# A change to a kernel

A Trainium2 kernel in raw Bass. Each change is traced through the code before it is run; then its result is given, and at the end why.

## The inputs

From the reference program:

~~~python
D_MODEL = 1024
BATCH = 1
SEQ = 2048
DEPTH = 2
GRID_W = 64
CTX_LEN = 256
N_EVEN = (DEPTH + 1) // 2
N_ODD = DEPTH // 2
EPS = 1e-6
GLA_HEADS = 4
GLA_DK = 64
GLA_DV = 128
GLA_GATE_RANK = 16
GLA_TAU = 16.0
GLA_CHUNK = 64
MLA_HEADS = 4
MLA_Q_RANK = 256
MLA_KV_RANK = 128
MLA_NOPE = 128
MLA_ROPE = 64
MLA_V = 128
ROPE_BASE = 10000.0
Q_BLOCK = 128
FOURIER_GROUPS = 4
FOURIER_GW = D_MODEL // FOURIER_GROUPS
D_FF = 2816
N_EXPERTS = 8
TOP_K = 2
D_FF_EXPERT = 3584
IN_SPLITS = (GLA_HEADS * GLA_DK, GLA_HEADS * GLA_DK, GLA_HEADS * GLA_DV, GLA_GATE_RANK, GLA_GATE_RANK,
             GLA_HEADS * GLA_DV, MLA_Q_RANK, MLA_KV_RANK, MLA_ROPE)
D_IN = (2 * GLA_HEADS * GLA_DK + 2 * GLA_HEADS * GLA_DV + 2 * GLA_GATE_RANK
        + MLA_Q_RANK + MLA_KV_RANK + MLA_ROPE)
MIX_WIDTH = GLA_HEADS * GLA_DV + MLA_HEADS * MLA_V
kernel_name = "hybrid_gla_mla_fnet_moe_dit"
~~~

The reference program's inputs, by name, type and shape:

~~~text
x: float32 [1, 2048, 1024]
c: float32 [1, 1024]
ctx: float32 [1, 256, 1024]
c_ctx: float32 [1024]
w_mod: float32 [2, 1024, 6144]
b_mod: float32 [2, 6144]
g_mix_pre: float32 [2, 1024]
g_mix_post: float32 [2, 1024]
g_ffn_pre: float32 [2, 1024]
g_ffn_post: float32 [2, 1024]
e_w_in: float32 [1, 1024, 2016]
e_w_gate_f: float32 [1, 16, 256]
e_b_gate_f: float32 [1, 256]
e_w_gate_b: float32 [1, 16, 256]
e_b_gate_b: float32 [1, 256]
e_gla_norm: float32 [1, 128]
e_q_norm: float32 [1, 256]
e_w_uq: float32 [1, 256, 768]
e_kv_norm: float32 [1, 128]
e_w_ukv: float32 [1, 128, 1024]
e_w_o: float32 [1, 1024, 1024]
e_w1: float32 [1, 1024, 2816]
e_w3: float32 [1, 1024, 2816]
e_w2: float32 [1, 2816, 1024]
o_w_o: float32 [1, 1024, 1024]
o_w_router: float32 [1, 1024, 8]
o_w1: float32 [1, 8, 1024, 3584]
o_w3: float32 [1, 8, 1024, 3584]
o_w2: float32 [1, 8, 3584, 1024]
~~~

## The kernel

This version passes the check below. Parts that the changes do not touch are left out, as marked.

~~~python
from contextlib import ExitStack
import numpy as np
import concourse.bass as bass
from concourse import mybir
F32 = mybir.dt.float32
U32 = mybir.dt.uint32
I32 = mybir.dt.int32
ALU = mybir.AluOpType
ACT = mybir.ActivationFunctionType
AXX = mybir.AxisListType.X
P = 128
BANK = 512
# ... lines 13 to 16 left out
NT = SEQ // P
# ... lines 18 to 21 left out
DK, DV = 64, 128
# ... lines 23 to 41 left out
    def sbuf(self, name, shape, dt=F32):
        return self.ctx.enter_context(self.nc.sbuf_tensor(f"{self.name}_{name}", shape, dt))
# ... lines 44 to 53 left out
def enter(nc, cc, w_mod, b_mod, g_mix_pre, g_ffn_pre, g_mix_post, g_ffn_post, src, w, dst, ident_d, cols_d, gate_d):
# ... lines 55 to 58 left out
    NCH = 6 * KD
# ... lines 60 to 377 left out
def dense(nc, mix_d, mix_gain, w_o, x0_d, gate0, cols, w1, w3, w2, gate1, x1_d, x2_d, ident_d, HX, clear):
# ... lines 379 to 396 left out
    with ExitStack() as ctx:
# ... lines 398 to 465 left out
        def mix(eng, ops, p, r):
# ... lines 467 to 476 left out
            ops.tensor_tensor(M4, M7, M4, ALU.subtract).then_inc(y_whole, 1)
# ... lines 478 to 766 left out
        def _(dve):
# ... lines 768 to 797 left out
            def token_sum(p, q):
# ... lines 799 to 809 left out
                nc.vector.tensor_tensor(out, left, right, ALU.subtract).then_inc(t_made, 1)
            def combine(u):
# ... lines 812 to 852 left out
                nc.vector.tensor_tensor(T[:, 2], T[:, 2], PS[:, 3, 0:HB], ALU.subtract).then_inc(comb, 1)
# ... lines 854 to 927 left out
        def _(pool):
            pool.memset(ZERO[:, :], 0.0).then_inc(zero_set, 1)
            pool.wait_ge(zero_set, 1)
            def weight_sums(u):
# ... lines 932 to 938 left out
                nc.gpsimd.tensor_tensor(SM[w][:, 0], A11, A21, ALU.subtract).then_inc(w_sums, 1)
# ... lines 940 to 942 left out
                nc.gpsimd.tensor_tensor(SM[w][:, 1], A21, A11, ALU.subtract).then_inc(w_sums, 1)
                pool.wait_ge(w_sums, SUMS * u + S2)
                nc.gpsimd.tensor_tensor(SM[w][:, 2], A12, SM[w][:, 1], ALU.subtract).then_inc(w_sums, 1)
            def right_sums(n):
# ... lines 947 to 950 left out
                nc.gpsimd.tensor_tensor(WT[0], B12, B11, ALU.subtract).then_inc(w2_sums, 1)
                pool.wait_ge(w2_sums, RSUMS * nth_sums(n) + 1)
                nc.gpsimd.tensor_tensor(B12, B22, B12, ALU.subtract).then_inc(w2_sums, 1)
                nc.gpsimd.tensor_tensor(WT[1], B22, WT[0], ALU.subtract).then_inc(w2_sums, 1)
                pool.wait_ge(w2_sums, RSUMS * nth_sums(n) + 3)
                nc.gpsimd.tensor_tensor(WT[2], WT[1], B21, ALU.subtract).then_inc(w2_sums, 1)
            def left_sums(n):
# ... lines 958 to 962 left out
                nc.gpsimd.tensor_tensor(SA[:, 1], AV[:, 0, 0], AV[:, 0, 1], ALU.subtract).then_inc(a_sums, 1)
# ... lines 964 to 966 left out
                nc.gpsimd.tensor_tensor(SA[:, 0], AV[:, 0, 1], AV[:, 0, 0], ALU.subtract).then_inc(a_sums, 1)
                made(3)
                nc.gpsimd.tensor_tensor(SA[:, 2], AV[:, 1, 0], SA[:, 0], ALU.subtract).then_inc(a_sums, 1)
# ... lines 970 to 987 left out
def mla(nc, proj_d, q_norm, kv_norm, rope_tok, w_uqT, w_uq_rope, w_ukT, w_ukv, rope_feat, ident_d, mix_d, w2_d, wt_d):
# ... lines 989 to 996 left out
    NCH, NG = len(chunks), len(groups)
# ... lines 998 to 1006 left out
    with ExitStack() as ctx:
# ... lines 1008 to 1121 left out
        def _(pool):
            for i in range(PIECES):
# ... lines 1124 to 1128 left out
                nc.gpsimd.tensor_tensor(BT[:, s, 0], B12, B11, ALU.subtract).then_inc(bt_made, 1)
                nc.gpsimd.tensor_tensor(BT[:, s, 2], B22, B12, ALU.subtract).then_inc(bt_made, 1)
                pool.wait_ge(bt_made, 4 * i + 1)
                nc.gpsimd.tensor_tensor(BT[:, s, 1], B22, BT[:, s, 0], ALU.subtract).then_inc(bt_made, 1)
                pool.wait_ge(bt_made, 4 * i + 3)
                nc.gpsimd.tensor_tensor(BT[:, s, 3], BT[:, s, 1], B21, ALU.subtract).then_inc(bt_made, 1)
        @block.tensor
        def _(pe):
# ... lines 1137 to 1206 left out
            def turn(u, j):
                k = u * NG + j
# ... lines 1209 to 1216 left out
            def weigh(u, a, z):
# ... lines 1218 to 1220 left out
                if first + a == 0:
                    pe.wait_ge(t_out, (2 * p + 2) * NG)
# ... lines 1223 to 1239 left out
            for u in range(NU + 4):
# ... lines 1241 to 1253 left out
                for j in range(2, NG):
# ... lines 1255 to 1322 left out
        def _(dve):
# ... lines 1324 to 1328 left out
                dve.wait_ge(rooted, n + 1)
                nc.vector.reciprocal(norms[:, n, 4:6], norms[:, n, 2:4]).then_inc(inverted, 1)
                if n == 0:
                    dve.wait_ge(rt_in, 16)
                if n >= 2:
                    dve.wait_ge(tr_done, n - 1)
                kr = x[:, KR:KR + ROPE].rearrange("p (a u n) -> p a u n", a=2, u=2)
                sn = RT[:, n, 1].rearrange("p (a u n) -> p a u n", a=2, u=2)
                r1 = R[:, s, 1].rearrange("p (a u n) -> p a u n", a=2, u=2)
                nc.vector.tensor_tensor(R[:, s, 0], x[:, KR:KR + ROPE], RT[:, n, 0], ALU.mult)
                nc.vector.tensor_tensor(r1[:, :, 0], kr[:, :, 1], sn[:, :, 0], ALU.mult)
                nc.vector.tensor_tensor(r1[:, :, 1], kr[:, :, 0], sn[:, :, 1], ALU.mult).then_inc(parts, 1)
                dve.wait_ge(inverted, n + 1)
                nc.vector.tensor_scalar(N[:, s], x[:, 0:QR], norms[:, n, 4:5], None, ALU.mult)
                nc.vector.scalar_tensor_tensor(ckv[:, n], x[:, KV:KV + KVR], norms[:, n, 5:6], G[:, :], ALU.mult, ALU.mult)
                dve.wait_ge(parts, n + 1)
                nc.vector.tensor_tensor(RD[:, s], R[:, s, 0:1].to_broadcast([P, 2, ROPE]), R[:, s, 1:2].to_broadcast([P, 2, ROPE]),
                                        ALU.add).then_inc(ready, 1)
            def take_keys(n):
                if n + 1 < NA:
                    normalise(n + 1)
                dve.wait_ge(out_a, n + 1)
                nc.vector.tensor_copy(ckvT[:, n * P:(n + 1) * P], ps[:, 6 + n % 2, 2 * P:3 * P]).then_inc(out_v, 1)
            def next_keys(b, i):
                if AHEAD + 4 * b + i < NA:
                    take_keys(AHEAD + 4 * b + i)
            def rotate(r):
                b, i = r // 2, r % 2
                tok = slice(b * BANK, (b + 1) * BANK)
                dve.wait_ge(qr_done, r + 1)
                nc.vector.tensor_tensor(QC[:, r % 2], ps[:, 2 + 2 * (r % 2)], RF[:, 0, tok], ALU.mult)
                nc.vector.tensor_tensor(QS[:, r % 2], ps[:, 3 + 2 * (r % 2)], RF[:, 1, tok], ALU.mult).then_inc(qr_part, 1)
                dve.wait_ge(qr_part, r + 1)
                nc.vector.tensor_tensor(QRA[0:ROPE, 2 * i, tok], QC[0:ROPE, r % 2], QS[0:ROPE, r % 2], ALU.add)
                nc.vector.tensor_tensor(QRA[ROPE:P, 2 * i + 1, tok], QC[ROPE:P, r % 2], QS[ROPE:P, r % 2], ALU.add).then_inc(qr_out, 1)
            normalise(0)
            for n in range(AHEAD):
                take_keys(n)
            dve.wait_ge(const_in, 48)
            for b in range(NB):
                rotate(2 * b)
                next_keys(b, 0)
                next_keys(b, 1)
                rotate(2 * b + 1)
                next_keys(b, 2)
                next_keys(b, 3)
            def copy(u, j):
                p = u // 2
                a, z = groups[j]
                dve.wait_ge(t_done, u * NG + j + 1)
                if j == 0 and u % 2 == 0 and p >= 2:
                    dve.wait_ge(pv_done, p - 1)
                nc.vector.tensor_copy(PT[:, p % 2, a:z, u % 2], ps[:, 5 + (u * NG + j) % 2, 0:(z - a) * P].rearrange("p (k n) -> p k n", n=P)).then_inc(t_out, 1)
            def invert(u):
                s = u % 2
                dve.wait_ge(exp_done, (u + 1) * NCH)
                nc.vector.reduce_sum(top[:, s, 2:3], stat[:, s, 1, 0:NCH], AXX).then_inc(sums, 1)
                dve.wait_ge(sums, u + 1)
                nc.vector.reciprocal(INV[:, u:u + 1], top[:, s, 2:3]).then_inc(inv_done, 1)
            for u in range(NU + 1):
                s = u % 2
                if u:
                    copy(u - 1, 0)
                    copy(u - 1, 1)
                    invert(u - 1)
                if u < NU:
                    for c, (a, z) in enumerate(chunks):
                        dve.wait_ge(s_done, u * NCH + c + 1)
                        last = nc.vector.reduce_max(stat[:, s, 0, c:c + 1], ps[:, c, 0:z - a], AXX)
                    last.then_inc(c_max, 1)
                    dve.wait_ge(c_max, u + 1)
                    nc.vector.reduce_max(top[:, s, 0:1], stat[:, s, 0, 0:NCH], AXX).then_inc(h_max, 1)
                    dve.wait_ge(h_max, u + 1)
                    nc.vector.tensor_scalar(top[:, s, 1:2], top[:, s, 0:1], -SCALE, None, ALU.mult).then_inc(neg_max, 1)
                if u:
                    for j in range(2, NG):
                        copy(u - 1, j)
def gla(nc, proj_d, w_gate, b_gate, cum_d, rest_d, mask_d, ident_d, mix_d):
    C = P // 2
    QK = HEADS * DK
# ... lines 1409 to 1415 stand in the diff
    def tile(i, d):
        if d == 0:
            return i
        return NC - 1 - i if i < NC else NA + NC - 1 - i
    def lat(i):
        return max(0, i + 1 - NC)
    place = {}
    for i in range(NA):
        for d in range(2):
            place.setdefault(tile(i, d), len(place))
    by_place = sorted(place, key=lambda t: place[t])
    z_banks = [by_place[g:g + 4] for g in range(0, NA, 4)]
    NZ = len(z_banks)
    last_tiles = [tile(i, d) - NC for i in range(HALF, NA) for d in range(2)]
    with ExitStack() as ctx:
        m = Memory(nc, ctx, "gl")
        X = m.sbuf("x", [P, 2, 2, 2 * QK])
        V = m.sbuf("v", [P, 2, 2, W])
        ZA = m.sbuf("za", [P, NA, 2 * RANK])
        ZT = m.sbuf("zt", [2 * RANK + 1, NA * P])
        WG = m.sbuf("wg", [2 * RANK + 1, HEADS, 2, DK])
        LA = m.sbuf("la", [P, 2, GT, 2 * QK])
        NEG = m.sbuf("neg", [P, GT, 2 * QK])
        ER = m.sbuf("er", [P, 2, 2, 2 * QK])
        EN = m.sbuf("en", [P, 2 * QK])
        ED = m.sbuf("ed", [P, 2, HEADS, 2])
        KT = m.sbuf("kt", [P, HEADS, P])
        QT = m.sbuf("qt", [P, 2, HEADS, P])
        AF = m.sbuf("af", [P, HEADS, P])
        AB = m.sbuf("ab", [P, HEADS, P])
        S = m.sbuf("s", [P, 4, HEADS, DV])
        O = m.sbuf("o", [P, NT, W])
        R = m.sbuf("r", [P, NT, W])
        SQ = m.sbuf("sq", [P, 2, W])
        CUM = m.sbuf("cum", [P, 2, P])
        REST = m.sbuf("rest", [P, 2, P])
        MASK = m.sbuf("mask", [P, 2, HEADS * P], I32)
        ident = m.sbuf("ident", [P, P])
        one = m.sbuf("one", [P, 1])
        eps = m.sbuf("eps", [P, 1])
        stat = m.sbuf("stat", [P, 3, NT, HEADS])
        psU = m.psum("psU", [P, BANK])
        psD = m.psum("psD", [P, BANK])
        psB = m.psum("psB", [P, 2, BANK])
        psT = m.psum("psT", [P, 2, BANK])
        psS = m.psum("psS", [P, 2, BANK])
        first_in, const_in, gates_in, mask_in = (m.sem(n) for n in ("first_in", "const_in", "gates_in", "mask_in"))
        wg_zeroed, zeroed, ones_set = (m.sem(n) for n in ("wg_zeroed", "zeroed", "ones_set"))
        x_in = [m.sem(f"x_in{s}") for s in range(2)]
        v_in = [m.sem(f"v_in{s}") for s in range(2)]
        r_in = [m.sem(f"r_in{g}") for g in range(NT // RB)]
        z_done, z_out, u_done, neg_done, u_out = (m.sem(n) for n in ("z_done", "z_out", "u_done", "neg_done", "u_out"))
        ex_done, ln_done, la_done = (m.sem(n) for n in ("ex_done", "ln_done", "la_done"))
        cum_done, d_done, exp_done, ed_done = (m.sem(n) for n in ("cum_done", "d_done", "exp_done", "ed_done"))
        scaled, k_scaled, kh_done, qk_done, qk_out = (m.sem(n) for n in ("scaled", "k_scaled", "kh_done", "qk_done", "qk_out"))
        at_done, at_out, ds_done, state = (m.sem(n) for n in ("at_done", "at_out", "ds_done", "state"))
        o_done, o_out, silu, squared = (m.sem(n) for n in ("o_done", "o_out", "silu", "squared"))
        rooted, inverted, mixed, stored = (m.sem(n) for n in ("rooted", "inverted", "mixed", "stored"))
        block = ctx.enter_context(nc.Block())
        CUMV = CUM[:, :, :].rearrange("p d n -> p (d n)")
        @block.sync
        def _(sp):
            sp.dma_start(ident[:, :], ident_d).then_inc(first_in, 16)
            sp.dma_start(ZA[:, :, :], proj_d[:, COL_Z:COL_R].rearrange("(t p) n -> p t n", p=P)).then_inc(first_in, 16)
            sp.wait_ge(wg_zeroed, 1)
            for d in range(2):
                sp.dma_start(WG[d * RANK:(d + 1) * RANK, :, d], w_gate[d].rearrange("r (h k) -> r h k", k=DK)).then_inc(gates_in, 16)
                sp.dma_start(WG[2 * RANK:2 * RANK + 1, :, d], b_gate[d].rearrange("r (h k) -> r h k", k=DK)).then_inc(gates_in, 16)
            for d in range(2):
                sp.dma_start(CUM[:, d], cum_d[d]).then_inc(const_in, 16)
                sp.dma_start(REST[:, d], rest_d[d]).then_inc(const_in, 16)
            for i in range(NA):
                if i >= 2:
                    sp.wait_ge(scaled, i - 1)
                    sp.wait_ge(kh_done, i - 1)
                for d in range(2):
                    sp.dma_start(X[:, i % 2, d], rows(proj_d[:, COL_Q:COL_V], tile(i, d))).then_inc(x_in[i % 2], 16)
                if i >= 2:
                    sp.wait_ge(ds_done, i - 1)
                    if lat(i - 2):
                        sp.wait_ge(o_done, lat(i - 2))
                for d in range(2):
                    sp.dma_start(V[:, i % 2, d], rows(proj_d[:, COL_V:COL_Z], tile(i, d))).then_inc(v_in[i % 2], 16)
                if i == 1:
                    sp.dma_start(MASK[:, :, :], mask_d).then_inc(mask_in, 16)
                if NC <= i < HALF:
                    for k in range(2 * (i - NC), 2 * (i - NC) + 2):
                        sp.dma_start(R[:, k], rows(proj_d[:, COL_R:COL_CQ], last_tiles[k] + NC)).then_inc(r_in[k // RB], 16)
            for k, t in enumerate(last_tiles):
                sp.wait_ge(mixed, k + 1)
                sp.dma_start(rows(mix_d[:, 0:W], t), O[:, t]).then_inc(stored, 16)
            sp.wait_ge(stored, 16 * NT)
        @block.tensor
        def _(pe):
            pe.wait_ge(first_in, 32)
            turned = (psT[:, 0], psT[:, 1], psS[:, 0], psS[:, 1], psD)
            for g, tiles in enumerate(z_banks):
                for q, t in enumerate(tiles):
                    last = nc.tensor.transpose(turned[g][0:2 * RANK, q * P:(q + 1) * P], ZA[:, t], ident[:, :])
                last.then_inc(z_done, 1)
            def gates(i):
                pe.wait_ge(z_out, max(place[tile(i, d)] for d in range(2)) // 4 + 1)
                if i:
                    pe.wait_ge(u_out, i)
                for d in range(2):
                    at = place[tile(i, d)] * P
                    last = nc.tensor.matmul(psU[:, :].rearrange("p (h d k) -> p d h k", h=HEADS, d=2)[:, d], ZT[:, at:at + P], WG[:, :, d],
                                            start=True, stop=True)
                last.then_inc(u_done, 1)
            def row_sums(i):
                la = LA[:, i // GT % 2, i % GT].rearrange("p (h d k) -> p d h k", h=HEADS, d=2)
                pe.wait_ge(la_done, i // GT + 1)
# ... lines 1528 to 1536 left out
            def decays(i):
                if i:
                    pe.wait_ge(ed_done, i)
                for h in range(HEADS):
                    for d in range(2):
                        ends = CUM[:, 0, C - 1:P:C] if d == 0 else CUMV[:, P - 1:P + 1]
                        last = nc.tensor.matmul(psD[d * C:(d + 1) * C, 2 * h:2 * h + 2], LA[:, i // GT % 2, i % GT, h * P + d * C:h * P + (d + 1) * C],
# ... lines 1544 to 1583 left out
                pe.wait_ge(state, 2 * i + 2)
                for h in range(HEADS):
                    for d, left in enumerate((AF, AB)):
                        nc.tensor.matmul(psS[:, d, h * DV:(h + 1) * DV], left[:, h], V[:, i % 2, d, h * DV:(h + 1) * DV],
                                         start=h == 0, stop=False, skip_group_check=True)
                for h in range(HEADS):
                    for c in range(2):
                        for d in range(2):
                            r = slice(d * C, (d + 1) * C)
                            before = 2 * i + (c if d == 0 else 1 - c)
                            last = nc.tensor.matmul(psS[c * C:(c + 1) * C, d, h * DV:(h + 1) * DV], QT[r, i % 2, h, c * C:(c + 1) * C],
                                                    S[r, before % 4, h], start=False, stop=True, skip_group_check=True)
                last.then_inc(o_done, 1)
            pe.wait_ge(gates_in, 64)
            pe.wait_ge(ones_set, 1)
            for i in range(EARLY):
                gates(i)
            pe.wait_ge(const_in, 64)
            pe.wait_ge(z_out, NZ)
            row_sums(0)
            decays(0)
            for i in range(NA):
                transposes(i)
                if i + 1 < NA:
                    row_sums(i + 1)
                products(i)
                if i + 1 < NA:
                    decays(i + 1)
                if i + EARLY < NA:
                    gates(i + EARLY)
                inner(i)
        @block.scalar
        def _(act):
            def logs(grp):
                act.wait_ge(u_out, (grp + 1) * GT)
                nc.scalar.activation(LA[:, grp % 2], LA[:, grp % 2], ACT.Exp).then_inc(ex_done, 1)
                act.wait_ge(ex_done, grp + 1)
                nc.scalar.activation(LA[:, grp % 2], LA[:, grp % 2], ACT.Ln, bias=one[:, 0:1]).then_inc(ln_done, 1)
            def exps(i):
                act.wait_ge(cum_done, i + 1)
                if i >= 2:
                    act.wait_ge(ds_done, i - 1)
                    act.wait_ge(scaled, i - 1)
                if i > NC:
                    act.wait_ge(qk_done, lat(i - 1))
                if i:
                    act.wait_ge(k_scaled, i)
                nc.scalar.activation(ER[:, i % 2], psB[:, :], ACT.Exp)
                nc.scalar.activation(EN[:, :], psB[:, 0], ACT.Exp, scale=-1.0).then_inc(exp_done, 1)
            def decay(i):
                act.wait_ge(d_done, i + 1)
                if i >= 2:
                    act.wait_ge(state, 2 * i - 2)
                nc.scalar.activation(ED[:, i % 2].rearrange("p h c -> p (h c)"), psD[:, 0:2 * HEADS], ACT.Exp).then_inc(ed_done, 1)
            def keep(i):
                act.wait_ge(o_done, lat(i))
                for d in range(2):
                    nc.scalar.activation(O[:, tile(i, d) - NC], psS[:, d], ACT.Copy).then_inc(o_out, 1)
            def open_gates(g):
                act.wait_ge(r_in[g], 16 * RB)
                nc.scalar.activation(R[:, g * RB:(g + 1) * RB], R[:, g * RB:(g + 1) * RB], ACT.Silu).then_inc(silu, 1)
            def squares(i):
                for d in range(2):
                    k = 2 * (i - HALF) + d
                    act.wait_ge(o_out, 2 * lat(i) - 1 + d)
                    if k >= 2:
                        act.wait_ge(squared, k - 1)
                    for h in range(HEADS):
                        last = nc.scalar.activation(SQ[:, k % 2, h * DV:(h + 1) * DV], O[:, last_tiles[k], h * DV:(h + 1) * DV], ACT.Square,
                                                    accum_out=stat[:, 0, k, h:h + 1])
                    last.then_inc(squared, 1)
                if (i - HALF) % FS == FS - 1:
                    act.wait_ge(squared, 2 * (i - HALF) + 2)
                    g = slice(2 * (i - HALF + 1 - FS), 2 * (i - HALF + 1))
                    nc.scalar.activation(stat[:, 1, g], stat[:, 0, g], ACT.Sqrt, bias=eps[:, 0:1], scale=1.0 / DV).then_inc(rooted, 1)
            act.wait_ge(ones_set, 1)
            logs(0)
            exps(0)
            decay(0)
            for i in range(NA):
# ... lines 1664 to 1677 stand in the diff
            nc.vector.memset(ZT[2 * RANK:2 * RANK + 1, :], 1.0)
            nc.vector.memset(eps[:, :], EPS)
            nc.vector.memset(one[:, :], 1.0).then_inc(ones_set, 1)
            def gates(i):
                grp, j = i // GT, i % GT
                dve.wait_ge(u_done, i + 1)
                if grp and j == 0:
                    dve.wait_ge(la_done, grp)
                nc.vector.tensor_scalar(NEG[:, j], psU[:, :], 0.0, None, ALU.min).then_inc(neg_done, 1)
                dve.wait_ge(neg_done, i + 1)
                if grp >= 2:
                    dve.wait_ge(d_done, i - 2 * GT + 1)
                nc.vector.scalar_tensor_tensor(LA[:, grp % 2, j], NEG[:, j], 2.0, psU[:, :], ALU.mult, ALU.subtract).then_inc(u_out, 1)
            def log_alpha(grp):
                dve.wait_ge(ln_done, grp + 1)
                nc.vector.tensor_tensor(LA[:, grp % 2], NEG[:, :], LA[:, grp % 2], ALU.subtract).then_inc(la_done, 1)
            def scale(i):
                dve.wait_ge(x_in[i % 2], 32 * (i // 2 + 1))
                dve.wait_ge(exp_done, i + 1)
                for d in range(2):
                    q = X[:, i % 2, d, 0:QK].rearrange("p (h k) -> p h k", k=DK)
                    eq = ER[:, i % 2, 0].rearrange("p (h d k) -> p d h k", h=HEADS, d=2)[:, d]
                    last = nc.vector.scalar_tensor_tensor(eq, q, float(DK) ** -0.5, eq, ALU.mult, ALU.mult)
                last.then_inc(scaled, 1)
            def states(i):
                dve.wait_ge(ds_done, i + 1)
                dve.wait_ge(ed_done, i + 1)
                if i == 0:
                    dve.wait_ge(zeroed, 1)
                for c in range(2):
                    n = 2 * i + c
                    if n:
                        dve.wait_ge(state, n)
                    for h in range(HEADS):
                        last = nc.vector.scalar_tensor_tensor(S[:, (n + 1) % 4, h], S[:, n % 4, h], ED[:, i % 2, h, c:c + 1],
                                                              psS[:, c, h * DV:(h + 1) * DV], ALU.mult, ALU.add)
                    last.then_inc(state, 1)
            def add(i):
                dve.wait_ge(o_done, lat(i))
                for d in range(2):
                    o = O[:, tile(i, d) - NC]
                    nc.vector.tensor_tensor(o, o, psS[:, d], ALU.add).then_inc(o_out, 1)
            def finish(i):
                g = (i - HALF) // FS
                if (i - HALF) % FS == 0:
                    dve.wait_ge(rooted, g + 1)
                    nc.vector.reciprocal(stat[:, 2, 2 * FS * g:2 * FS * (g + 1)], stat[:, 1, 2 * FS * g:2 * FS * (g + 1)]).then_inc(inverted, 1)
                    dve.wait_ge(inverted, g + 1)
                for k in range(2 * (i - HALF), 2 * (i - HALF) + 2):
                    o = O[:, last_tiles[k]]
                    dve.wait_ge(silu, k // RB + 1)
                    for h in range(HEADS):
                        q = slice(h * DV, (h + 1) * DV)
                        last = nc.vector.scalar_tensor_tensor(o[:, q], o[:, q], stat[:, 2, k, h:h + 1], R[:, k, q], ALU.mult, ALU.mult)
                    last.then_inc(mixed, 1)
            for g, tiles in enumerate(z_banks):
                bank = (psT[:, 0], psT[:, 1], psS[:, 0], psS[:, 1], psD)[g]
                dve.wait_ge(z_done, g + 1)
                nc.vector.tensor_copy(ZT[0:2 * RANK, 4 * g * P:(4 * g + len(tiles)) * P], bank[0:2 * RANK, 0:len(tiles) * P]).then_inc(z_out, 1)
                if g == 0:
                    gates(0)
                    gates(1)
            gates(2)
            log_alpha(0)
            for i in range(GT, EARLY):
                gates(i)
            scale(0)
            for i in range(NA):
                if i % GT == 1 and i // GT + 1 < NG:
                    log_alpha(i // GT + 1)
                if i >= NC:
                    dve.wait_ge(qk_done, lat(i))
                    nc.vector.tensor_copy(QT[:, i % 2], psT[:, 0].rearrange("p (h n) -> p h n", h=HEADS))
                    if i > NC:
                        dve.wait_ge(at_done, lat(i) - 1)
                    nc.vector.tensor_copy(KT[:, :, :], psT[:, 1].rearrange("p (h n) -> p h n", h=HEADS)).then_inc(qk_out, 1)
                    dve.wait_ge(at_done, lat(i))
                    if i > NC:
                        dve.wait_ge(o_done, lat(i) - 1)
                    if i == NC:
                        dve.wait_ge(mask_in, 16)
                        dve.wait_ge(zeroed, 1)
                    nc.vector.copy_predicated(AF[:, :, :].rearrange("p h n -> p (h n)"), MASK[:, 0], psT[:, 0])
                    nc.vector.copy_predicated(AB[:, :, :].rearrange("p h n -> p (h n)"), MASK[:, 1], psT[:, 1]).then_inc(at_out, 1)
                states(i)
                if i + 1 < NA:
                    scale(i + 1)
                if i + EARLY < NA:
                    gates(i + EARLY)
                if i >= HALF + 1 + FS:
                    finish(i - 1 - FS)
                if i >= HALF:
                    add(i)
            for i in range(NA - 1 - FS, NA):
                finish(i)
        @block.gpsimd
        def _(pool):
            pool.memset(WG[:, :, :, :], 0.0).then_inc(wg_zeroed, 1)
            pool.memset(AF[:, :, :], 0.0)
            pool.memset(AB[:, :, :], 0.0)
            pool.memset(S[:, 0], 0.0).then_inc(zeroed, 1)
            for i in range(NA):
                pool.wait_ge(x_in[i % 2], 32 * (i // 2 + 1))
                pool.wait_ge(exp_done, i + 1)
                for d in range(2):
                    k = X[:, i % 2, d, QK:2 * QK].rearrange("p (h k) -> p h k", k=DK)
# ... lines 1784 to 1786 left out
                for d in range(2):
                    k = X[:, i % 2, d, QK:2 * QK].rearrange("p (h k) -> p h k", k=DK)
# ... lines 1789 to 1797 left out
def fourier(nc, HX, tw1_d, tw2_d, dft_d, alt_d, wa_d, wb_d, x_d, order_d, gate, cols_mix, cols, w_router, iota_d, tri_d, ones_d, rows_d, level_d, x_out, xs_d,
# ... lines 1799 to 1808 left out
    with ExitStack() as ctx:
# ... lines 1810 to 1857 left out
        psU = m.psum("psU", [P, 2, 2, BANK])
# ... lines 1859 to 1947 left out
        def _(pe):
# ... lines 1949 to 2011 left out
            def minus(o, h):
# ... lines 2013 to 2019 left out
                for g in range(GR):
                    last = nc.tensor.matmul(psU[:, h, 1], AT[:, 2 * g + 1, rs], WA[:, g, hs], start=g == 0, stop=g == GR - 1)
                last.then_inc(v_done, 1)
            def plus(o, h):
                b, t = TILES[o]
                rs, hs = slice(t * P, (t + 1) * P), slice(h * BANK, (h + 1) * BANK)
                for g in range(GR):
                    nc.tensor.matmul(psU[:, h, 0], AT[:, 2 * g, rs], WP[:, g, hs], start=g == 0, stop=False)
                nc.tensor.matmul(psU[:, h, 0], AL[:, rs], WM[:, hs], start=False, stop=True).then_inc(u_done, 1)
# ... lines 2029 to 2104 left out
            nc.tensor.matmul(psU[:, 0, 0, 0:NE], ONE[:, :], MS[:, NT], start=True, stop=True).then_inc(total_done, 1)
            ranks(8)
            pe.wait_ge(reached, 1)
            for q in range(2 * NS):
                last = nc.tensor.matmul(psU[0:1, 1, 0, q * (NE + 1):(q + 1) * (NE + 1)], LV[0:LEVELS, 1 + q:2 + q], REACH[0:LEVELS, :],
# ... lines 2110 to 2112 left out
            nc.tensor.transpose(psU[0:SEGS, 0, 1, 0:1], PRE, ident[0:1, 0:1])
            nc.tensor.transpose(psU[0:SEGS, 0, 1, 1:2], DIF[:, :], ident[0:1, 0:1]).then_inc(turned, 1)
            pe.wait_ge(past_set, 1)
            for q, left in enumerate((EDGE[:, 1:2], LV[0:SEGS, 1 + 2 * NS:2 + 2 * NS], LV[0:SEGS, 2 + 2 * NS:3 + 2 * NS])):
                last = nc.tensor.matmul(psU[0:1, 1, 1, q * LIST:(q + 1) * LIST], left, PAST[:, :], start=True, stop=True)
            last.then_inc(list_done, 1)
        @block.scalar
        def _(act):
# ... lines 2121 to 2133 left out
            def minus(o):
                for h in range(2):
# ... lines 2136 to 2138 left out
                    nc.scalar.activation(VS[:, h], psU[:, h, 1], ACT.Copy).then_inc(v_out, 1)
# ... lines 2140 to 2201 left out
        def _(dve):
# ... lines 2203 to 2215 left out
            def folds(q):
# ... lines 2217 to 2221 left out
                then(nc.vector.tensor_tensor(h2, h0, h2, ALU.subtract))
# ... lines 2223 to 2225 left out
                then(nc.vector.tensor_tensor(h3, h1, h3, ALU.subtract))
# ... lines 2227 to 2229 left out
                then(nc.vector.tensor_tensor(e, e, h0, ALU.subtract))
# ... lines 2231 to 2233 left out
                then(nc.vector.tensor_tensor(h1[:, hi], h1[:, lo], h1[:, hi], ALU.subtract))
                settled(0)
                then(nc.vector.tensor_tensor(h1[:, lo], h2[:, hi], h3[:, hi], ALU.subtract))
# ... lines 2237 to 2266 left out
            def combine(o, h):
# ... lines 2268 to 2271 left out
                for n in range(i, FIRST[o + 1]):
# ... lines 2273 to 2276 left out
                    last = nc.vector.tensor_tensor(Y[n % YD][:, hs], psU[:, h, 0], VS[:, h], ALU.subtract if n == i else ALU.add)
# ... lines 2278 to 2383 left out
            nc.vector.tensor_tensor(GG[:, 0], TOP[:, :, 1], TOP[:, :, 0], ALU.subtract).then_inc(gap_made, 1)
            dve.wait_ge(total_done, 1)
            nc.vector.scalar_tensor_tensor(REACH[0:LEVELS, 0:NE], psU[0:LEVELS, 0, 0, 0:NE], LV[0:LEVELS, 0:1], IOS[0:LEVELS, :],
# ... lines 2387 to 2390 left out
            SEG, TAKEN = (psU[0:1, 1, 0, q * SEGS:(q + 1) * SEGS].rearrange("a (t e) -> a t e", t=NS) for q in range(2))
# ... lines 2392 to 2403 left out
            nc.vector.tensor_tensor(DIF[:, :], COD[:, 1:], COD[:, 0:SEGS], ALU.subtract).then_inc(edges_set, 1)
# ... lines 2405 to 2407 left out
            settle(nc.vector.tensor_copy(EDGE[:, :], psU[0:SEGS, 0, 1, 0:2]))
            nc.vector.tensor_scalar(PAST[:, :], LV[0:SEGS, 3 + 2 * NS:3 + 2 * NS + LIST], EDGE[:, 0:1], None, ALU.is_ge).then_inc(past_set, 1)
            dve.wait_ge(list_done, 1)
            first_row, expert, halves = (psU[0:1, 1, 1, q * LIST:(q + 1) * LIST] for q in range(3))
# ... lines 2412 to 2518 left out
def experts(nc, xs_d, cols, ident_d, w1, w3, w2, wt, CT, GG, GK, ys_d, x_d, LAND, land_in):
# ... lines 2520 to 2529 left out
    with ExitStack() as ctx:
# ... lines 2531 to 2683 left out
        def _(pool):
            def weight_sums(u, s, w, pairs):
# ... lines 2686 to 2689 left out
                nc.gpsimd.tensor_tensor(SM[:, w, 0], A11, A21, ALU.subtract).then_inc(sums["s3"], 1)
# ... lines 2691 to 2693 left out
                nc.gpsimd.tensor_tensor(SM[:, w, 1], A21, A11, ALU.subtract).then_inc(sums["s2"], 1)
                pool.wait_ge(sums["s2"], u + 1)
                nc.gpsimd.tensor_tensor(SM[:, w, 2], A12, SM[:, w, 1], ALU.subtract).then_inc(sums["s4"], 1)
            def left_sums(i, j, f, t, h):
# ... lines 2698 to 2703 left out
                nc.gpsimd.tensor_tensor(SA[:, 1], A11, A21, ALU.subtract).then_inc(left, 1)
# ... lines 2705 to 2707 left out
                nc.gpsimd.tensor_tensor(SA[:, 0], A21, A11, ALU.subtract).then_inc(left, 1)
                pool.wait_ge(left, done + 3)
                nc.gpsimd.tensor_tensor(SA[:, 2], A12, SA[:, 0], ALU.subtract).then_inc(left, 1)
            def recombine(i, j, t, h):
# ... lines 2712 to 2724 left out
                nc.gpsimd.tensor_tensor(YO[:, 1, 0], M7, M4, ALU.subtract).then_inc(c_made, 1)
# ... lines 2726 to 2915 left out
        def _(dve):
# ... lines 2917 to 2931 left out
            def sum_parts(j, at, step):
# ... lines 2933 to 2948 left out
                def made(part):
                    k = part % HK
                    if step == 0 and part < HK:
                        last = nc.vector.tensor_tensor(out(0, k), quarter(0, 1, k), quarter(0, 0, k), ALU.subtract)
                        if k == HK - 1:
                            last.then_inc(a_part, 1)
                    elif step == 0:
# ... lines 2956 to 2958 left out
                        nc.vector.tensor_tensor(out(2, k), quarter(1, 1, k), quarter(0, 1, k), ALU.subtract)
                    elif part < HK:
                        if k == 0:
                            dve.wait_ge(a_part, j * 2 + 1)
                        last = nc.vector.tensor_tensor(out(1, k), quarter(1, 1, k), out(0, k), ALU.subtract)
                        if k == HK - 1:
                            last.then_inc(a_part, 1)
                    else:
                        if k == 0:
                            dve.wait_ge(a_part, j * 2 + 2)
                        last = nc.vector.tensor_tensor(out(3, k), out(1, k), quarter(1, 0, k), ALU.subtract)
# ... lines 2970 to 2983 left out
            for t, h in enumerate(HALVES):
# ... lines 2985 to 2987 left out
                with dve.Fori(0, n) as i:
# ... lines 2989 to 2991 left out
                    def combine(g, w, hooks):
# ... lines 2993 to 3016 left out
                        nc.vector.tensor_tensor(slot(3), slot(2), PS[:, 2, 0:h], ALU.subtract).then_inc(comb["c21"], 1)
# ... lines 3018 to 3141 left out
    for d, upto, after in (("f", j <= i, j > i), ("b", j >= i, j < i)):
# ... lines 3143 to 3208 left out
~~~

## The check

Each version is built for the chip and then run in the instruction-level simulator with its race detector on. The run must end, and the outputs must be finite and agree with the reference within bounds. A version can fail by a data race, a semaphore race, a deadlock, NaN or inf, wrong values, a read of memory that it has not written, or a refusal by the build. The simulator fills memory that was never written with NaN and refuses most reads of bytes that still belong to an earlier tile.

## Change 1, to the kernel above

~~~diff
--- before.py
+++ after.py
@@ -1409,7 +1409,7 @@
     W = HEADS * DV
     GT = 3
     NG = NA // GT
-    EARLY = 5
+    EARLY = 2 * GT
     HALF = NC + NT // 2
     FS = 2
     RB = 4
@@ -1664,14 +1664,14 @@
                 if i + 1 < NA:
                     exps(i + 1)
                     decay(i + 1)
+                if i % GT == 0 and i // GT + 1 < NG:
+                    logs(i // GT + 1)
+                if i >= 4 and i % 2 == 0 and i // 2 - 2 < NT // RB:
+                    open_gates(i // 2 - 2)
                 if i > HALF:
                     squares(i - 1)
                 if NC <= i < HALF:
                     keep(i)
-                if i % GT == 0 and i // GT + 1 < NG:
-                    logs(i // GT + 1)
-                if i >= 4 and i % 2 == 0 and i // 2 - 2 < NT // RB:
-                    open_gates(i // 2 - 2)
             squares(NA - 1)
         @block.vector
         def _(dve):
~~~

### Trace

1. The diff in order.
 - `EARLY = 5` becomes `2 * GT`, which is 6. It touches psU, NEG, LA, `u_done`, `u_out`, `neg_done` and `la_done`, through `gates` on PE and DVE.
 - On the scalar engine, `logs` and `open_gates` move ahead of `squares` and `keep` in an iteration. This touches LA, R, SQ, O, `ex_done`, `ln_done` and `silu`.

2. Constants. SEQ 2048 over P 128 gives NT = 16 and CTX_LEN 256 gives two context tiles, so NC = 2, NA = 18, NG = 6, HALF = 10. Groups are i // 3.

3. Does the PE prologue run with six gates? `for i in range(EARLY): gates(i)` now includes i = 5. Its tiles are 5 and 14, at places 8 and 9, so it waits for `z_out` >= 3 and for `u_out` >= 5. DVE supplies `z_out` up to 5 in the bank loop, and `u_out` 5 comes from its own `gates(4)`. PE also needs `u_out` before each overwrite of psU, and DVE's last psU read is the instruction that increments it. That closes the psU reuse.

4. Does the DVE prologue run? `gates(0)`, `gates(1)` and `gates(2)` bring `u_out` to 3. `log_alpha(0)` waits for `ln_done` >= 1, which scalar `logs(0)` gives after `u_out` >= 3; then `la_done` = 1. `for i in range(GT, EARLY)` runs 3, 4, 5. `gates(3)` has grp 1, j 0 and waits for `la_done` >= 1: met. `gates(5)` writes NEG[:, 2] and LA[:, 1, 2]; NEG[:, 2] was last read by `log_alpha(0)`, which the `la_done` wait has already covered. `u_out` reaches 6.

5. Scalar iteration 0: `exps(1)`, `decay(1)`, then `logs(1)`, since 0 % 3 == 0. It waits for `u_out` >= 6, already supplied, and gives `ln_done` = 2. At i = 0 neither `squares`, `keep` nor `open_gates` fires, so the order there is unchanged.

6. DVE iteration 0. `i % GT == 1` is false, so no `log_alpha`. `i >= NC` is false. `states(0)` runs, then `scale(1)`, which needs `exp_done` >= 2; PE's `row_sums(1)` needs `la_done` >= 1, and scalar's `exps(1)` precedes `logs(1)`. Then `if i + EARLY < NA: gates(i + EARLY)` calls `gates(6)`. PE issues its part after `u_out` 6, so `u_done` >= 7 is available.

7. Who satisfies the next wait in `gates(6)`? Here grp = 2 and j = 0, so `if grp and j == 0: dve.wait_ge(la_done, grp)` asks for `la_done` >= 2. The second increment comes from `log_alpha(1)`, the line ending `.then_inc(la_done, 1)`. DVE calls `log_alpha(i // GT + 1)` when i % 3 == 1, so `log_alpha(1)` stands at the head of iteration 1. `gates(6)` stands in iteration 0, ahead of it in the same instruction stream. The Trainium skill (The Big Picture) gives each engine one instruction stream with its own program counter, so the later call cannot be reached while the earlier wait stands.

8. Could another engine raise `la_done`? The DVE code is printed whole. The PE lines that remain only wait on it (`la_done, i // GT + 1`), a count of one per group. Another increment would break that count. Some PE and Pool lines are left out; the printed uses all fit one producer.

9. Comparison with EARLY = 5: `gates(6)` falls in iteration 1, after `log_alpha(1)` at its head, so the wait is met there. The middle trip shows the same phase: `gates(9)` needs `la_done` 3 from `log_alpha(2)` at i = 4, and with 6 it falls at i = 3, one iteration too soon. The last group fails alike: `gates(15)` at i = 9 against `log_alpha(5)` at i = 13 - 0 - 0.

10. Correction of step 9: `log_alpha(5)` is at i = 13 and `gates(15)` needs `la_done` 5, from `log_alpha(4)` at i = 10; with 6 it falls at i = 9. The phase slip is one iteration in every group.

11. The scalar reorder. `open_gates(g)` waits on `r_in[g]`; its DMAs are issued in SP iterations 2 to 9. The first call is at i = 4 for g = 0, whose pieces are issued at SP i = 2 and 3. `keep(4)` now follows it, yet these loads do not depend on `keep(4)`: SP at i = 3 needs only `o_done` from earlier tiles. None of this is reached, since the stop comes in iteration 0.

12. Weighing. The self-wait on DVE at `gates(6)` holds on every schedule, and nothing ahead of it showed an unordered access. PE, scalar and Pool then starve behind DVE. The forecast is a hang.

Verdict before the run: it deadlocks (chance of passing: 3 in 100).

### Result

The version deadlocked.

~~~text
DeadlockException: Deadlock detected!
simulate(): machine quiescent with 34 timeline(s) still parked — deadlock:
  core 0 I-2129: parked on SemWait { wait: SyncWait { sync_type: semaphore, id: 171, ant_name: Some("gl_scaled"), wait_mode: sem_ge_imm, wait_value: Some(3), wait_reg: None }, receive_overhead_ns: 0 }
  core 0 I-2419: parked on SemWait { wait: SyncWait { sync_type: semaphore, id: 163, ant_name: Some("gl_u_out"), wait_mode: sem_ge_imm, wait_value: Some(7), wait_reg: None }, receive_overhead_ns: 29 }
  core 0 I-3774: parked on SemWait { wait: SyncWait { sync_type: semaphore, id: 167, ant_name: Some("gl_cum_done"), wait_mode: sem_ge_imm, wait_value: Some(4), wait_reg: None }, receive_overhead_ns: 4 }
  core 0 I-4135: parked on SemWait { wait: SyncWait { sync_type: semaphore, id: 166, ant_name: Some("gl_la_done"), wait_mode: sem_ge_imm, wait_value: Some(2), wait_reg: None }, receive_overhead_ns: 7 }
[cut]
~~~

## Trying a fix

Step 7 found this fault. I-4135, parked on `gl_la_done` at 2, is DVE in `gates(6)`, ahead of its own `log_alpha(1)`; PE's `gates(7)` wants `gl_u_out` 7. `log_alpha` can run at `i % GT == 0`, after `scale(i + 1)`; at the head it would withhold `qk_out`.

~~~diff
--- before.py
+++ after.py
@@ -1744,6 +1744,4 @@
             scale(0)
             for i in range(NA):
-                if i % GT == 1 and i // GT + 1 < NG:
-                    log_alpha(i // GT + 1)
                 if i >= NC:
                     dve.wait_ge(qk_done, lat(i))
@@ -1763,4 +1761,6 @@
                 if i + 1 < NA:
                     scale(i + 1)
+                if i % GT == 0 and i // GT + 1 < NG:
+                    log_alpha(i // GT + 1)
                 if i + EARLY < NA:
                     gates(i + EARLY)
~~~

Each `gates(i + 6)` with j = 0 now follows `log_alpha(i // GT + 1)`, giving the `la_done` count it wants. `logs` of that group needs `u_out` i + 6, supplied in iteration i - 1, and `decay(i + 1)`, whose DVE suppliers precede the new place. LA reuse stays guarded by `d_done` i + 1, NEG by `la_done`. The risk is a wait in left-out PE lines of `products` that closes a cycle with scalar, which seems unlikely. Chance of passing: 88 in 100.

The patched version passed the check.

The run confirms that `log_alpha` before `gates(i + EARLY)` meets every `la_done` wait and that no race follows; it was not run on a chip. This cures the fault and keeps both parts of the change. DVE now waits in the same iteration for scalar's `decay(i + 1)` and `logs`. The words on `qk_out` and on the suppliers of `decay(i + 1)` guess at left-out PE lines. That `log_alpha` must stand after `scale(i + 1)` is not shown either: the `la_done` counts ask only that it stand ahead of `gates(i + EARLY)`, and no place between `states(i)` and `scale(i + 1)` was tried.

## Why change 1 failed

The rule that decides the case comes from the code and the Trainium skill's Big Picture page: each engine has its own instruction stream and program counter, so a wait that only a later instruction of the same stream can satisfy never ends. At `EARLY = 5` the same line stood safe, since `gates(6)` came in iteration 1, after `log_alpha(1)` at its head. A chip would hang as well; not run.

The trace in hindsight. The forecast was right, and step 7 decided it. Step 9's "`gates(15)` at i = 9 against `log_alpha(5)` at i = 13" is false: `gates(15)` needs `la_done` 5, which `log_alpha(4)` gives at i = 10; step 10 corrects it. Step 11's "SP at i = 3 needs only `o_done` from earlier tiles" is false: `lat(1)` is 0, so SP has no `o_done` wait there and waits on `scaled`, `kh_done` and `ds_done` at 2. Step 8 rested in part on left-out PE and Pool lines; the message, parked at `gl_la_done` 2, settles that no other increment came. Its "None of this is reached" is false for the loads: SP is parked on `gl_scaled` at 3, which is its wait at i = 4, so the R loads of SP i = 2 and 3 had been issued. `open_gates(0)` and `keep(4)` were not reached, since scalar is parked on `gl_cum_done` at 4, in `exps(3)` of iteration 2.

To carry over. When a lookahead constant moves a call earlier in a loop, take each wait inside that call and find where the matching increment is issued: on the same engine it must stand earlier in the stream, and on another engine it must not itself wait for something behind the moved call. Here a group's reuse wait ran one trip ahead of it.
